# A change to a kernel

A Trainium2 kernel in Tile. Each change is traced through the code before it is run; then its result is given, and at the end why.

## The inputs

From the reference program:

~~~python
D_MODEL = 1024
BATCH = 1
SEQ = 256
DEPTH = 2
GRID_W = 64
CTX_LEN = 256
EPS = 1e-6
ROPE_BASE = 10000.0
Q_BLOCK = 128
F32 = jnp.float32
ML_HEADS = 4
ML_DH = 64
ML_W = ML_HEADS * ML_DH
ML_CHUNK = 128
ML_COLS = 4 * ML_W + 4 * ML_HEADS
MLA_HEADS = 4
MLA_Q_RANK = 192
MLA_KV_RANK = 128
MLA_NOPE = 64
MLA_ROPE = 32
MLA_V = 64
MLA_W = MLA_HEADS * MLA_V
MLA_COLS = MLA_Q_RANK + MLA_KV_RANK + MLA_ROPE
SW_HEADS = 4
SW_KV_HEADS = 2
SW_DH = 64
SW_WINDOW = 128
SW_BLOCK = 128
SW_W = SW_HEADS * SW_DH
SW_COLS = (SW_HEADS + 2 * SW_KV_HEADS) * SW_DH
LRU_W = 256
LRU_BLOCKS = 4
LRU_BW = LRU_W // LRU_BLOCKS
LRU_CONV = 4
LRU_C = 8.0
LRU_COLS = 2 * LRU_W
D_IN = ML_COLS + MLA_COLS + SW_COLS + LRU_COLS
D_MIX = ML_W + MLA_W + SW_W + LRU_W
COL_SPLITS = (ML_COLS, ML_COLS + MLA_COLS, ML_COLS + MLA_COLS + SW_COLS)
D_FF = 2816
N_EXPERTS = 8
TOP_K = 2
D_FF_EXPERT = 3584
kernel_name = 'hybrid_mlstm_mla_swa_rglru_moe_dit'
~~~

The reference program's inputs, by name, type and shape:

~~~text
x: float32 [1, 256, 1024]
c: float32 [1, 1024]
ctx: float32 [1, 256, 1024]
c_ctx: float32 [1024]
ada_w: float32 [2, 1024, 6144]
ada_b: float32 [2, 6144]
norm_mix: float32 [2, 1024]
norm_ffn: float32 [2, 1024]
w_in: float32 [2, 1024, 2416]
w_out: float32 [2, 1024, 1024]
ml_gate_b: float32 [2, 16]
ml_out_norm: float32 [2, 256]
mla_q_norm: float32 [2, 192]
mla_w_uq: float32 [2, 192, 384]
mla_kv_norm: float32 [2, 128]
mla_w_ukv: float32 [2, 128, 512]
mla_q_gain: float32 [2, 96]
mla_k_gain: float32 [2, 96]
sw_q_gain: float32 [2, 64]
sw_k_gain: float32 [2, 64]
sw_sink: float32 [2, 4]
lru_conv_w: float32 [2, 4, 256]
lru_conv_b: float32 [2, 256]
lru_wa: float32 [2, 2, 4, 64, 64]
lru_ba: float32 [2, 2, 256]
lru_wx: float32 [2, 2, 4, 64, 64]
lru_bx: float32 [2, 2, 256]
lru_lam: float32 [2, 2, 256]
ffn_w13: float32 [1, 1024, 5632]
ffn_w2: float32 [1, 2816, 1024]
moe_router: float32 [1, 1024, 8]
moe_router_b: float32 [1, 8]
moe_w13: float32 [1, 8, 1024, 7168]
moe_w2: float32 [1, 8, 3584, 1024]
~~~

## The kernel

This version passes the check below. Parts that the changes do not touch are left out, as marked.

~~~python
from contextlib import ExitStack, contextmanager
from itertools import chain
import numpy as np
import concourse.bass as bass
import concourse.tile as tile
from concourse import mybir
F32 = mybir.dt.float32
F32R = mybir.dt.float32r
I32 = mybir.dt.int32
AF = mybir.ActivationFunctionType
OP = mybir.AluOpType
AX = mybir.AxisListType
PSUM = bass.MemoryType.PSUM
D = 1024
KD = 8
NT = 512
CT, LT = slice(0, 256), slice(256, 512)
SEGS = (CT, LT)
EPS = 1e-6
D_FF = 2816
FE = 3584
NE = 8
CONST_COLS = {
# ... lines 24 to 28 left out
OFF, SPAN = {}, {}
# ... lines 30 to 36 left out
NCONST = _o
def shape_constants():
    c = np.zeros((128, NCONST), np.float32)
    def put(name, a):
        _, _, o, w = OFF[name]
        c[:a.shape[0], o:o + w] = a
# ... lines 43 to 52 left out
    def rope(dim):
        nf = dim // 4
        fr = (np.float32(10000.0) ** (-np.arange(nf, dtype=np.float32) / np.float32(nf))).astype(np.float32)
        cs = np.ones((4, 128, dim), np.float32)
        sn = np.zeros((4, 128, dim), np.float32)
        for h, q in enumerate((rows, cols)):
            a = q.astype(np.float32)[:, None] * fr[None, :]
            co, si = np.cos(a), np.sin(a)
            o = h * dim // 2
            cs[2:, :, o:o + dim // 2] = np.concatenate([co, co], 1).reshape(2, 128, -1)
            sn[2:, :, o:o + dim // 2] = np.concatenate([-si, si], 1).reshape(2, 128, -1)
        return [x.transpose(1, 0, 2).reshape(128, -1) for x in (cs, sn)]
    for n, dim in (("mla", 32), ("swa", 64)):
        cs, sn = rope(dim)
# ... lines 67 to 77 left out
    put("iota", np.tile(np.arange(320), (128, 1)))
    put("idx8", np.tile(np.arange(8), (128, 1)))
    put("rev8", np.tile(8 - np.arange(8), (128, 1)))
    put("tri8", np.tile((np.arange(8)[None, :] < np.arange(8)[:, None]).reshape(1, 64), (128, 1)))
    return c
class Parts:
    def __init__(self, tiles, n):
        self.tiles, self.n = tiles, n
    def __getitem__(self, ix):
        _, k, *rest = ix
        return self.tiles[k // self.n][(slice(None), k % self.n, *rest)]
class Net:
    def __init__(self, tc, I, out, dbg=None, stage=99):
        self.tc, self.nc, self.I, self.out, self.dbg, self.stage = tc, tc.nc, I, out, dbg or {}, stage
        self.es = ExitStack()
        self.cp = self.es.enter_context(tc.tile_pool(name="const", bufs=1))
        self.cst = {}
        self.n = self.nsplit = self.pool_lo = 0
    @contextmanager
    def psum(self, name, **tags):
        with self.tc.tile_pool(name=name, bufs=1, space=PSUM) as self.ps:
            self.banks = tags
            yield
    def dump(self, name, ap, rows=None):
        if name in self.dbg:
            dst = self.dbg[name]
            self.nc.sync.dma_start(dst, ap)
    def C(self, name):
        g, o, _, w = OFF[name]
        return self.cst[g][:, o:o + w]
    def load_consts(self, group, mk):
        a, b = SPAN[group]
        self.cst[group] = mk("c_" + group, (128, b - a))
        self.nc.scalar.dma_start(self.cst[group], self.I["consts"][:, a:b])
    def bank(self, tag="A"):
        self.n += 1
        if tag not in self.banks:
            tag = next(iter(self.banks))
        return self.ps.tile([128, 512], F32, name=f"bank{tag}{self.n}", tag=tag, bufs=self.banks[tag])
    def load_w(self, shape, name, *parts):
        r = self.wp.tile(shape, F32, name=name, tag="raw", bufs=self.nraw)
        for d, src in parts:
            self.nc.sync.dma_start(d(r), src)
        return r
    def split_w(self, raw, shape, name):
        n = shape[1] // 2
        sh = [128, n, shape[2]]
        his, los = [], []
        with self.tc.high_priority(offset=self.ahead):
            for i in range(2):
                src = raw[:, i * n:(i + 1) * n]
                hi = self.wp.tile(sh, F32R, name=name + "h", tag="whi", bufs=self.nhl)
                lo = self.wp.tile(sh, F32R, name=name + "l", tag="wlo", bufs=self.nhl)
# ... lines 131 to 135 left out
                los.append(lo)
        return Parts(his, n), Parts(los, n)
    def raw(self, name, shape):
        return self.wp.tile(list(shape), F32, name=name, tag="raw", bufs=self.nraw)
    def weights(self, shape, name, src):
        with self.tc.high_priority(offset=self.ahead):
            r = self.load_w(shape, name, (lambda t: t, src))
        return self.split_w(r, shape, name)
    def setup(self):
        nc, cp, I = self.nc, self.cp, self.I
        self.load_consts("base", lambda n, s: cp.tile(list(s), F32, name=n))
# ... lines 147 to 149 left out
        nc.gpsimd.memset(p2, 1.0)
        rr = lambda a: a.rearrange("(r p) -> r p", p=128)
        q = nc.scalar
        q.dma_start(p2[0:8], I["c"].rearrange("o (r p) -> (o r) p", p=128))
        q.dma_start(p2[8:16], rr(I["c_ctx"]))
        for l in range(2):
# ... lines 156 to 158 left out
            q.dma_start(p1[o + 16:o + 64], rr(I["ada_b"][l]))
        f = lambda a: a.flatten_outer_dims()
        g = nc.gpsimd
        g.dma_start(p2[16:32], I["lru_conv_w"].rearrange("l j (c p) -> (l j c) p", p=128))
        g.dma_start(p2[32:36], I["lru_conv_b"].rearrange("l (c p) -> (l c) p", p=128))
        g.dma_start(p2[36:44], I["lru_ba"].rearrange("l d (c p) -> (l d c) p", p=128))
        g.dma_start(p2[44:52], I["lru_bx"].rearrange("l d (c p) -> (l d c) p", p=128))
        g.dma_start(p2[52:60], I["lru_lam"].rearrange("l d (c p) -> (l d c) p", p=128))
        g.dma_start(p2[60:64], I["ml_out_norm"].rearrange("l (c p) -> (l c) p", p=128))
        g.dma_start(p2[64:66], I["mla_kv_norm"])
        g.dma_start(p2[66:68], I["mla_q_norm"][:, 0:128])
        g.dma_start(p2[68:70, 0:64], I["mla_q_norm"][:, 128:192])
        g.dma_start(p2[70:72, 0:64], I["mla_q_gain"][:, 0:64])
        g.dma_start(p2[72:74, 0:64], I["mla_k_gain"][:, 0:64])
        g.dma_start(p2[74:76, 96:112], I["ml_gate_b"])
        self.pc1 = cp.tile([128, 128], F32, name="pc1")
        self.pc2 = cp.tile([128, 128], F32, name="pc2")
        for src, dst in ((p2, self.pc2), (p1, self.pc1)):
            b = self.bank()
            nc.tensor.transpose(b[:, 0:128], src, self.ident)
            nc.vector.tensor_copy(dst, b[:, 0:128])
        self.eps = cp.tile([128, 1], F32, name="eps")
        nc.vector.memset(self.eps, EPS)
        self.rowp = cp.tile([128, 2, 196], F32, name="rowp")
        o = 0
        for n, a, w in (("sw_q_gain", 0, 64), ("sw_k_gain", 0, 64), ("mla_q_gain", 64, 32), ("mla_k_gain", 64, 32),
                        ("sw_sink", 0, 4)):
            s = I[n][:, a:a + w]
            g.dma_start(self.rowp[:, :, o:o + w],
                        bass.AP(tensor=s.tensor, offset=s.offset, ap=[[0, 128], [s.shape[1] if a == 0 and w in (64, 4) else 96, 2], [1, w]]))
            o += w
        sl = cp.tile([128, 16], F32, name="sl")
        c16 = self.pc2[:, 0:16]
        nc.scalar.activation(sl, c16, AF.Exp, scale=-1.0)
        nc.vector.tensor_scalar(sl, sl, 1.0, None, op0=OP.add)
        nc.vector.reciprocal(sl, sl)
        nc.vector.tensor_tensor(sl, sl, c16, op=OP.mult)
        self.stat = cp.tile([128, 8, 4], F32R, name="stat")
        slv = sl.rearrange("p (s k) -> p k s", s=2)
        nc.scalar.activation(self.stat[:, :, 0:2], slv, AF.Copy)
        nc.vector.tensor_tensor(self.stat[:, :, 2:4], slv, self.stat[:, :, 0:2].bitcast(F32), op=OP.subtract)
        self.sl = sl
        self.mod = [cp.tile([128, 48, 2], F32, name=f"mod{l}") for l in range(2)]
        self.amod = {}
    def load_x(self):
        nc, cp = self.nc, self.cp
        self.xT = [cp.tile([128, NT], F32, name=f"xT{k}") for k in range(KD)]
        srcs = [self.I["ctx"], self.I["x"]]
        raws = []
        for s in range(2):
            raws.append(self.load_w([128, 2, D], f"xin{s}", (lambda t: t, srcs[s].rearrange("o (t p) d -> p (o t) d", p=128))))
        for k in range(KD):
            b = self.bank()
            for t in range(4):
                nc.tensor.transpose(b[:, t * 128:(t + 1) * 128], raws[t // 2][:, t % 2, k * 128:(k + 1) * 128], self.ident)
            if k % 2:
                nc.scalar.activation(self.xT[k], b, AF.Copy)
            else:
                nc.vector.tensor_copy(self.xT[k], b)
    def ada_src(self, l, n, u):
        return self.I["ada_w"][l, u * 512:(u + 1) * 512, n * 512:(n + 1) * 512].rearrange("(k p) c -> p k c", p=128)
    def ada_bias(self, l, n):
        o = l * 64 + 16 + 4 * n
        return self.pc1[:, o:o + 4].unsqueeze(2)
    def ada_chunk(self, l, n):
        nc = self.nc
        b = self.bank()
        for u in range(2):
            hi, lo = self.weights([128, 4, 512], "ada", self.ada_src(l, n, u))
            for k in range(4):
                for i, w in enumerate((hi, lo)):
                    nc.tensor.matmul(b[0:4], lhsT=self.stat[:, u * 4 + k, :], rhs=w[:, k, :],
                                     start=(u == 0 and k == 0 and i == 0), stop=(u == 1 and k == 3 and i == 1))
        row = self.wp.tile([4, 512], F32, name="adarow", tag="adat", bufs=1)
        nc.scalar.activation(row, b[0:4], AF.Copy)
        b2 = self.bank()
        for j in range(4):
            nc.tensor.matmul(b2[:, 2 * j:2 * j + 2], lhsT=row[:, j * 128:(j + 1) * 128],
                             rhs=self.C("sel4")[0:4], start=True, stop=True)
        nc.vector.tensor_tensor(self.mod[l][:, 4 * n:4 * n + 4, :], b2[:, 0:8].rearrange("p (j s) -> p j s", s=2),
                                self.ada_bias(l, n).to_broadcast([128, 4, 2]), op=OP.add)
    def ada_vec(self, l, n, mk, segs=(0, 1), pool_segs=()):
        nc = self.nc
        acc = mk("adaacc", (128, 2, 512))
        for u in range(2):
            r = mk("adav", (128, 4, 512))
            nc.sync.dma_start(r, self.ada_src(l, n, u))
            for k in range(4):
                for m in segs:
                    sc = self.sl[:, 8 * m + 4 * u + k:8 * m + 4 * u + k + 1]
                    a = acc[:, m]
                    first = u == 0 and k == 0
                    if m in pool_segs:
                        t = a
                        if not first:
                            t = mk("adat", (128, 512))
                        nc.gpsimd.tensor_scalar(t, r[:, k], sc, 1.0, op0=OP.mult, op1=OP.mult)
                        if not first:
                            nc.gpsimd.tensor_tensor(a, a, t, op=OP.add)
                    elif first:
                        nc.vector.tensor_scalar(a, r[:, k], sc, None, op0=OP.mult)
                    else:
                        nc.vector.scalar_tensor_tensor(a, r[:, k], sc, a, op0=OP.mult, op1=OP.add)
        m0, ns = segs[0], len(segs)
        with self.tc.high_priority():
            b = self.bank("C")
            for j in range(4):
                for m in segs:
                    nc.tensor.matmul(b[:, 2 * j + m:2 * j + m + 1], lhsT=acc[:, m, j * 128:(j + 1) * 128],
                                     rhs=self.C("ones")[:, 0:1], start=True, stop=True)
            nc.vector.tensor_tensor(self.mod[l][:, 4 * n:4 * n + 4, m0:m0 + ns],
                                    b[:, 0:8].rearrange("p (j s) -> p j s", s=2)[:, :, m0:m0 + ns],
                                    self.ada_bias(l, n).to_broadcast([128, 4, ns]), op=OP.add)
            if l == 1 and n >= 10:
                b = self.bank("C")
                nc.tensor.matmul(b, lhsT=self.C("ones"), rhs=acc[:, 0], start=True, stop=True)
                s = self.g2row[:, (n - 10) * 512:(n - 9) * 512]
                nc.vector.tensor_tensor(s, b, s, op=OP.add)
    def scale_mod(self, l, which, ns=2):
        a = self.cp.tile([128, 8, 2], F32, name=f"am{l}{which}")
        o = 8 + 24 * which
        g = self.pc1[:, l * 64 + 8 * which:l * 64 + 8 * which + 8].unsqueeze(2).to_broadcast([128, 8, ns])
        self.nc.vector.scalar_tensor_tensor(a[:, :, 0:ns], self.mod[l][:, o:o + 8, 0:ns], 1.0, g, op0=OP.add, op1=OP.mult)
        self.amod[l, which] = a
    def make_h(self, l, which, mk, segs=(0, 1)):
        nc = self.nc
        c0, c1 = (0 if 0 in segs else 256), 512
        w = c1 - c0
        t0 = c0 // 128
        acc = mk("sqa", F32)
        for k in range(KD):
            sq = acc if k == 0 else mk("sq", F32)
            nc.scalar.activation(sq[:, :w], self.xT[k][:, c0:c1], AF.Square)
            if k:
                (nc.gpsimd if k < KD - 1 else nc.vector).tensor_tensor(acc[:, :w], acc[:, :w], sq[:, :w], op=OP.add)
        b = self.bank()
        for t in range(w // 128):
            nc.tensor.matmul(b[:, t:t + 1], lhsT=acc[:, t * 128:(t + 1) * 128], rhs=self.C("ones")[:, 0:1], start=True, stop=True)
        rc = self.sm(f"rc{l}{which}", (128, 4))
        self.rstd(rc[:, t0:], b[:, 0:4 - t0], D)
        rs = self.bank()
        dg = mk("dgr", F32)
        for t in range(t0, 4):
            nc.vector.tensor_scalar(dg[:, t * 128:(t + 1) * 128], self.ident, rc[:, t:t + 1], None, op0=OP.mult)
        nc.tensor.matmul(rs[:, c0:], lhsT=self.C("ones"), rhs=dg[:, c0:], start=True, stop=True)
        a = self.amod[l, which]
        sh = 24 * which
        hh, hl = [], []
        for k in range(KD):
            h = mk(f"hh{k}", F32R)
            lo = mk(f"hl{k}", F32R)
            hA = mk("hA", F32)
            for s in segs:
                m = 1 - s
                c = SEGS[s]
                nc.vector.scalar_tensor_tensor(hA[:, c], self.xT[k][:, c], a[:, k, m:m + 1], rs[:, c], op0=OP.mult, op1=OP.mult)
                shc = self.mod[l][:, sh + k, m:m + 1]
                nc.scalar.activation(h[:, c], hA[:, c], AF.Identity, bias=shc)
                nc.vector.scalar_tensor_tensor(lo[:, c], hA[:, c], shc, h[:, c].bitcast(F32), op0=OP.add, op1=OP.subtract)
            hh.append(h)
            hl.append(lo)
        return hh, hl
    def mm3(self, out, whi, wlo, hhi, hlo, start, stop):
        t = self.nc.tensor
        t.matmul(out, lhsT=whi, rhs=hhi, start=start, stop=False)
        t.matmul(out, lhsT=whi, rhs=hlo, start=False, stop=False)
        t.matmul(out, lhsT=wlo, rhs=hhi, start=False, stop=stop)
    N2, N6 = 31, 7
    def T2(self, name, dt=F32, shape=(128, NT)):
        return self.mp.tile(list(shape), dt, name=name, tag="t2", bufs=self.N2)
    def T6(self, name, shape):
        return self.mp.tile(list(shape), F32, name=name, tag="t6", bufs=self.N6)
    def win_unit(self, l, segs, name):
        W = sum(w for _, _, w in segs)
        with self.tc.high_priority(offset=self.ahead):
            r = self.load_w([128, 8, W], name,
                            *[(lambda t, o=o, w=w: t[:, :, o:o + w],
                               self.I["w_in"][l, :, c:c + w].rearrange("(k p) c -> p k c", p=128)) for o, c, w in segs])
        return self.split_w(r, [128, 8, W], name)
    def proj_T(self, w, a, b, c0=0):
        hi, lo = w
        bk = self.bank()
        for k in range(KD):
            self.mm3(bk[0:b - a, c0:], hi[:, k, a:b], lo[:, k, a:b], self.hh[k][:, c0:], self.hl[k][:, c0:],
                     k == 0, k == KD - 1)
        return bk
    def proj_N(self, w, t, W):
        hi, lo = w
        bk = self.bank()
        T = self.nc.tensor
        s = slice(t * 128, (t + 1) * 128)
        for k in range(KD):
            T.matmul(bk[:, :W], lhsT=self.hh[k][:, s], rhs=hi[:, k, :], start=(k == 0), stop=False)
            T.matmul(bk[:, :W], lhsT=self.hh[k][:, s], rhs=lo[:, k, :], start=False, stop=False)
            T.matmul(bk[:, :W], lhsT=self.hl[k][:, s], rhs=hi[:, k, :], start=False, stop=(k == KD - 1))
        return bk
    def emit_y(self, i, y, c0):
        nc, mp = self.nc, self.mp
        hi = self.T2(f"yh{i}", F32R)
        lo = self.T2(f"yl{i}", F32R)
        nc.scalar.activation(hi[:, c0:], y[:, c0:], AF.Copy)
        nc.vector.tensor_tensor(lo[:, c0:], y[:, c0:], hi[:, c0:].bitcast(F32), op=OP.subtract)
        self.yh[i], self.yl[i] = hi, lo
    def rstd(self, out, ss, dim):
        V = self.nc.vector
        n = ss.shape[-1]
        x, u = (self.mp.tile([128, n], F32, name=f"nw{i}", tag=f"nw{i}", bufs=2) for i in range(2))
        yi = self.mp.tile([128, n], I32, name="nwi", tag="nwi", bufs=2)
# ... lines 367 to 374 left out
    def tables(self, l):
# ... lines 376 to 379 left out
        sw = mp.tile([128, 192], F32, name="gsw")
# ... lines 381 to 385 left out
        self.tab = mp.tile([128, 2, 4, 192], F32, name="tab")
# ... lines 387 to 390 left out
    def mlstm_gates(self, l, gs):
# ... lines 392 to 399 left out
        V = nc.vector
# ... lines 401 to 405 left out
        def scan(dst, d0, d1, init, op0, op1):
            V.tensor_tensor_scan(dst[0:32], d0(0, None), d1(0, None), init, op0=op0, op1=op1)
            r = dst[32:64]
            V.tensor_tensor_scan(r[:, CT][:, ::-1], d0(1, CT), d1(1, CT), init, op0=op0, op1=op1)
            V.tensor_tensor_scan(r[:, LT][:, ::-1], d0(1, LT), d1(1, LT), r[:, 0:1], op0=op0, op1=op1)
        def view(t):
            return lambda d, s: t[0:32] if d == 0 else t[32:64, s][:, ::-1]
        ones = lambda d, s: self.C("ones")[32 * d:32 * d + 32, 0:1].to_broadcast([32, 512 if d == 0 else 256])
        scan(bb, ones, view(lf), 0.0, OP.mult, OP.add)
        V.tensor_tensor(av, bi[0:64], bb, op=OP.subtract)
# ... lines 416 to 422 left out
        self.acol = mp.tile([128, 4, 64], F32, name="acol")
        self.emcol = mp.tile([128, 4, 64], F32, name="emcol")
# ... lines 425 to 427 left out
    def mlstm(self, l, full):
        nc, mp = self.nc, self.mp
        V = nc.vector
# ... lines 431 to 437 left out
        for h in range(4):
            hp = slice(64 * (h % 2), 64 * (h % 2) + 64)
            E = [self.T6(f"E{d}", (128, nsl, 128)) for d in range(2)]
# ... lines 441 to 488 left out
            for d in range(2):
# ... lines 490 to 497 left out
                den = mp.tile([128, nt], F32, name="den", tag="den", bufs=4)
# ... lines 499 to 504 left out
                else:
                    tmp = mp.tile([128, nt, 64], F32, name="htmp", tag="htmp", bufs=2)
# ... lines 507 to 511 left out
        ss = mp.tile([128, nt * 4], F32, name="hss")
# ... lines 513 to 525 left out
    def attend(self, i0, full, heads, sink=None):
        nc, mp = self.nc, self.mp
        V = nc.vector
# ... lines 529 to 531 left out
        for t in tt:
            nk = 2 if t < 2 else 4
            w = nk * 128
            sm = mp.tile([128, 4], F32, name="sm", tag="sm", bufs=4)
            ob = self.bank("B")
            nm = mp.tile([128, 4], F32, name="nm", tag="nm", bufs=4)
            for h, (qT, kT, vv, oc) in enumerate(heads):
# ... lines 539 to 541 left out
                if loc:
                    o = 5 - t
                    nc.tensor.matmul(b[:, o * 128:(o + 1) * 128], lhsT=self.ident,
                                     rhs=self.C("swa_m0" if t == 2 else "swa_m1"), start=False, stop=True)
                V.tensor_reduce(nm[:, h:h + 1], b[:, :w], axis=AX.X, op=OP.max)
                if sink is not None:
                    V.tensor_scalar(nm[:, h:h + 1], nm[:, h:h + 1], sink[:, h:h + 1], -1.0, op0=OP.max, op1=OP.mult)
                else:
                    V.tensor_scalar(nm[:, h:h + 1], nm[:, h:h + 1], -1.0, None, op0=OP.mult)
                P = self.T2("P")
                nc.scalar.activation(P[:, :w], b[:, :w], AF.Exp, bias=nm[:, h:h + 1], accum_out=sm[:, h:h + 1])
                bt = self.bank("B")
                for s in range(nk):
                    nc.tensor.transpose(bt[:, s * 128:(s + 1) * 128], P[:, s * 128:(s + 1) * 128], self.ident)
                PT = self.T2("PT")
# ... lines 557 to 563 left out
            if sink is not None:
                es = mp.tile([128, 4], F32, name="es", tag="es", bufs=2)
                V.tensor_tensor(es, nm, sink, op=OP.add)
                nc.scalar.activation(es, es, AF.Exp)
                V.tensor_tensor(sm, sm, es, op=OP.add)
# ... lines 569 to 584 left out
    def rope(self, dst, x, parts, t0, nf, tmp):
        nc = self.nc
        nt, nh, w = x.shape[1:]
        pr = lambda a: a.rearrange("p t h (a s f) -> p (t h a) s f", s=2, f=nf)
        nc.scalar.activation(pr(tmp), pr(x)[:, :, ::-1, :], AF.Copy)
        for a, z, o in parts:
            tb = lambda i: self.tab[:, i, t0:t0 + nt, o:o + w].unsqueeze(2).to_broadcast([128, nt, z - a, w])
            nc.gpsimd.tensor_tensor(tmp[:, :, a:z], tmp[:, :, a:z], tb(1), op=OP.mult)
            nc.vector.tensor_tensor(x[:, :, a:z], x[:, :, a:z], tb(0), op=OP.mult)
        nc.vector.tensor_tensor(dst, x, tmp, op=OP.add)
    def mla(self, l, full):
        nc, mp = self.nc, self.mp
        V = nc.vector
# ... lines 598 to 603 left out
        Q = self.T6("Q", (128, nq, 4, 96))
        K = self.T6("K", (128, 4, 4, 96))
# ... lines 606 to 620 left out
        kr = mp.tile([128, 4, 1, 32], F32, name="kr")
        V.tensor_copy(kr.rearrange("p t h c -> p (t h c)"), bk[:, 0:128])
        n1, n2 = 16, nq * 4
        ss = mp.tile([128, n1 + 2 * n2 + 4], F32, name="mss")
# ... lines 625 to 633 left out
        sq = mp.tile([128, 4, 32], F32, name="krsq")
# ... lines 635 to 638 left out
        def bc(a, z, w):
            return ss[:, a:z].unsqueeze(2).to_broadcast([128, z - a, w])
        V.tensor_tensor(Kv[:, :, 0:64], Kv[:, :, 0:64], bc(0, n1, 64), op=OP.mult)
        V.tensor_tensor(Qv[:, :, 0:64], Qv[:, :, 0:64], bc(n1, n1 + n2, 64), op=OP.mult)
# ... lines 643 to 647 left out
        self.rope(kr, kr, ((0, 1, 160),), 0, 8, mp.tile([128, 4, 1, 32], F32, name="krt"))
        nc.gpsimd.tensor_copy(K[:, :, :, 64:96], kr.to_broadcast([128, 4, 4, 32]))
        gq = mp.tile([96, 1], F32, name="gq")
        V.tensor_scalar(gq, self.pc2[0:96, 70 + l:71 + l], 96.0 ** -0.5, None, op0=OP.mult)
        heads = []
        for h in range(4):
# ... lines 654 to 662 left out
            nc.scalar.activation(kT, b[0:96], AF.Copy, scale=self.pc2[0:96, 72 + l:73 + l])
            heads.append((qT, kT, (lambda s, h=h: vm[:, s, h, :]), 64 * h))
        self.attend(2, full, heads)
    def swa(self, l, full):
        nc, mp = self.nc, self.mp
        V = nc.vector
        t0 = 0 if full else 2
        X = self.swx
# ... lines 671 to 673 left out
        ss = mp.tile([128, 24], F32, name="xss")
# ... lines 675 to 690 left out
        for kv in range(2):
            for g in range(2):
                p = slice(64 * kv, 64 * kv + 64)
                heads.append((xt[g][p], xt[2][p], (lambda s, kv=kv: self.swv[:, s, kv, :]), 64 * (2 * kv + g)))
        self.attend(4, full, heads, self.rowp[:, l, 192:196])
    def lru_params(self, l):
# ... lines 697 to 705 left out
        t = mp.tile([128, 4], F32, name="lamt")
        self.nsp = mp.tile([128, 8], F32, name="nsp")
# ... lines 708 to 714 left out
    def lru_gates(self, l):
        nc, mp = self.nc, self.mp
        V = nc.vector
        self.uc, self.sig = [], {}
        for c in range(2):
            u = self.uT[c].rearrange("p (s t) -> p s t", s=2)
            y = self.T2(f"uc{c}", shape=(128, 2, 256))
            cw = lambda j: self.pc2[:, 16 + l * 8 + j * 2 + c:17 + l * 8 + j * 2 + c]
            cb = self.pc2[:, 32 + 2 * l + c:33 + 2 * l + c]
            V.tensor_scalar(y, u, cw(2), cb, op0=OP.mult, op1=OP.add)
# ... lines 725 to 739 left out
    def lru_scan(self, l):
        nc, mp = self.nc, self.mp
        V = nc.vector
        sig, th, self.hsc = self.sig, {}, {}
        for c in range(2):
# ... lines 745 to 755 left out
            for d in range(2):
# ... lines 757 to 761 left out
                else:
                    rv = lambda x, s: x[:, s][:, ::-1]
                    V.tensor_tensor_scan(rv(h, CT), rv(a, CT), rv(b, CT), 0.0, op0=OP.mult, op1=OP.add)
                    V.tensor_tensor_scan(rv(h, LT), rv(a, LT), rv(b, LT), h[:, 0:1], op0=OP.mult, op1=OP.add)
                self.hsc[c, d] = h
    def lru_out(self, full):
        nc = self.nc
        c0 = 0 if full else 256
        cs = slice(c0, NT)
        for c in range(2):
            h = self.hsc[c, 0]
            nc.gpsimd.tensor_tensor(h[:, cs], h[:, cs], self.hsc[c, 1][:, cs], op=OP.add)
            nc.vector.tensor_tensor(h[:, cs], self.gg[c][:, cs], h[:, cs], op=OP.mult)
    def mixer(self, l, full):
        nc, mp = self.nc, self.mp
        A = nc.scalar.activation
        V = nc.vector
# ... lines 779 to 782 left out
        T = self.T2
# ... lines 784 to 836 left out
            b = self.proj_T(w, c * 128, c * 128 + 128, q0)
            t = T(f"qT{c}")
            A(t[:, q0:], b[:, q0:], AF.Copy, scale=0.125)
            self.qT.append(t)
        w = self.win_unit(l, [(0, 512, 256)], "wV")
        self.v = self.T6("v", (128, 4, 4, 65))
        nc.gpsimd.memset(self.v[:, :, :, 64:65], 1.0)
        for t in range(4):
            b = self.proj_N(w, t, 256)
            V.tensor_copy(self.v[:, t, :, 0:64], b[:, 0:256].rearrange("p (h c) -> p h c", c=64))
        self.mlstm_gates(l, tb)
        self.mlstm(l, full)
        w = self.win_unit(l, [(0, 1232, 128)], "wB")
        b = self.proj_T(w, 0, 128)
        self.ckvg, sc = T("ckvg"), T("sc")
        A(self.ckvg, b, AF.Copy, scale=self.pc2[:, 64 + l:65 + l])
        A(sc, b, AF.Square)
        b = self.bank("B")
        one = self.C("ones")[:, 0:1]
        for t in range(4):
            s = slice(t * 128, (t + 1) * 128)
            if t >= t0:
                nc.tensor.matmul(b[:, t:t + 1], lhsT=sa[:, s], rhs=one, start=True, stop=False)
                nc.tensor.matmul(b[:, t:t + 1], lhsT=sb[0:64, s], rhs=one[0:64], start=False, stop=True)
            nc.tensor.matmul(b[:, 4 + t:5 + t], lhsT=sc[:, s], rhs=one, start=True, stop=True)
        rs = self.mla_rs = mp.tile([128, 8], F32, name="mrs")
        self.rstd(rs[:, t0:4], b[:, t0:4], 192)
        self.rstd(rs[:, 4:8], b[:, 4:8], 128)
        w = self.win_unit(l, [(0, 1392, 256)], "wSq")
        self.swx = self.T6("swx", (128, 4, 6, 64))
        if not full:
            nc.gpsimd.memset(self.swx[:, 0:2, 0:4, :], 0.0)
        for t in range(t0, 4):
            b = self.proj_N(w, t, 256)
            A(self.swx[:, t, 0:4, :].rearrange("p (g k) c -> p k g c", g=2), b[:, 0:256].rearrange("p (k g c) -> p k g c", k=2, g=2), AF.Copy)
        w = self.win_unit(l, [(0, 1648, 256)], "wSk")
        self.swv = self.T2("swv", shape=(128, 4, 2, 64))
        for t in range(4):
            b = self.proj_N(w, t, 256)
            A(self.swx[:, t, 4:6, :], b[:, 0:128].rearrange("p (k c) -> p k c", k=2), AF.Copy)
            V.tensor_copy(self.swv[:, t], b[:, 128:256].rearrange("p (k c) -> p k c", k=2))
        for c in range(2):
            self.emit_y(6 + c, self.hsc[c, 0], q0)
        self.mla(l, full)
        self.swa(l, full)
    def w_out(self, l, full):
        nc = self.nc
        q0 = 0 if full else 256
        for u in range(4):
            hi, lo = self.weights([128, 8, 256], "wo", self.I["w_out"][l, :, u * 256:(u + 1) * 256].rearrange("(k p) c -> p k c", p=128))
            for j in range(2):
                m = 2 * u + j
                b = self.bank()
                for k in range(KD):
                    s = slice(j * 128, j * 128 + 128)
                    self.mm3(b[:, q0:], hi[:, k, s], lo[:, k, s], self.yh[k][:, q0:], self.yl[k][:, q0:], k == 0, k == KD - 1)
                for sg in ((0, 1) if full else (1,)):
                    c = SEGS[sg]
                    nc.vector.scalar_tensor_tensor(self.xT[m][:, c], b[:, c], self.mod[l][:, 16 + m, 1 - sg:2 - sg],
                                                   self.xT[m][:, c], op0=OP.mult, op1=OP.add)
    def ffn(self, l, fp):
        nc = self.nc
        w13, w2 = self.I["ffn_w13"][0], self.I["ffn_w2"][0]
        for f0, nf in ((0, 8), (8, 8), (16, 6)):
            uh, ul = [], []
            for p in range(nf // 2):
                c = (f0 + 2 * p) * 128
                ws = []
                for o, n in ((0, "wa"), (D_FF, "wg")):
                    ws.append(self.weights([128, 8, 256], n, w13[:, o + c:o + c + 256].rearrange("(k p) c -> p k c", p=128)))
                for j in range(2):
                    s = slice(j * 128, j * 128 + 128)
                    bs = []
                    for hi, lo in ws:
                        b = self.bank()
                        for k in range(KD):
                            self.mm3(b, hi[:, k, s], lo[:, k, s], self.hh[k], self.hl[k], k == 0, k == KD - 1)
                        bs.append(b)
                    sg = fp.tile([128, NT], F32, name="sg", tag="sg", bufs=2)
                    nc.scalar.activation(sg, bs[1], AF.Silu)
                    u = fp.tile([128, NT], F32, name="u", tag="u", bufs=2)
                    nc.vector.tensor_tensor(u, bs[0], sg, op=OP.mult)
                    hi = fp.tile([128, NT], F32R, name="uh", tag="uT", bufs=18)
                    lo = fp.tile([128, NT], F32R, name="ul", tag="uT", bufs=18)
                    nc.scalar.activation(hi, u, AF.Copy)
                    nc.vector.tensor_tensor(lo, u, hi.bitcast(F32), op=OP.subtract)
                    uh.append(hi)
                    ul.append(lo)
            for q in range(4):
                hi, lo = self.weights([128, nf, 256], "w2", w2[f0 * 128:(f0 + nf) * 128, q * 256:(q + 1) * 256]
                                      .rearrange("(k p) c -> p k c", p=128))
                for j in range(2):
                    m = 2 * q + j
                    s = slice(j * 128, j * 128 + 128)
                    b = self.bank()
                    for k in range(nf):
                        self.mm3(b, hi[:, k, s], lo[:, k, s], uh[k], ul[k], k == 0, k == nf - 1)
                    for sg in range(2):
                        c = SEGS[sg]
                        nc.vector.scalar_tensor_tensor(self.xT[m][:, c], b[:, c], self.mod[l][:, 40 + m, 1 - sg:2 - sg],
                                                       self.xT[m][:, c], op0=OP.mult, op1=OP.add)
    U2 = 29
    def S2(self, name, dt=F32, shape=(128, NT)):
        return self.mp.tile(list(shape), dt, name=name, tag="u2", bufs=self.U2)
    def sm(self, name, shape, dt=F32):
        return self.mp.tile(list(shape), dt, name=name)
    def route(self):
        nc = self.nc
        V = nc.vector
        rt = self.sm("rt", (128, 8, 8))
        nc.gpsimd.dma_start(rt, self.I["moe_router"][0].rearrange("(k p) e -> p k e", p=128))
        rb = self.sm("rb", (128, 8))
        s = self.I["moe_router_b"]
        nc.gpsimd.dma_start(rb, bass.AP(tensor=s.tensor, offset=s.offset, ap=[[0, 128], [1, 8]]))
        rh, rl = self.sm("rh", (128, 8, 8), F32R), self.sm("rl", (128, 8, 8), F32R)
        nc.scalar.activation(rh, rt, AF.Copy)
        V.tensor_tensor(rl, rt, rh.bitcast(F32), op=OP.subtract)
        lg = self.sm("lg", (128, 2, 8))
        b = self.bank()
        for t in range(2):
            c = slice(256 + t * 128, 384 + t * 128)
            o = b[:, t * 8:t * 8 + 8]
            for k in range(KD):
                nc.tensor.matmul(o, lhsT=self.hh[k][:, c], rhs=rh[:, k], start=(k == 0), stop=False)
                nc.tensor.matmul(o, lhsT=self.hh[k][:, c], rhs=rl[:, k], start=False, stop=False)
                nc.tensor.matmul(o, lhsT=self.hl[k][:, c], rhs=rh[:, k], start=False, stop=(k == KD - 1))
        b8 = lambda a: a.unsqueeze(1).to_broadcast([128, 2, 8])
        c8 = lambda a: a.unsqueeze(2).to_broadcast([128, 2, 8])
        V.tensor_tensor(lg, b[:, 0:16].rearrange("p (t e) -> p t e", e=8), b8(rb), op=OP.add)
        rev = self.C("rev8")
        m = self.sm("m12", (128, 2, 2))
        oh = [self.sm(f"oh{i}", (128, 2, 8)) for i in range(2)]
        tm, mx = self.sm("tm8", (128, 2, 8)), self.sm("mx", (128, 2))
        for i in range(2):
            V.tensor_reduce(m[:, i], lg, axis=AX.X, op=OP.max)
            V.tensor_tensor(tm, lg, c8(m[:, i]), op=OP.is_equal)
            V.tensor_tensor(tm, tm, b8(rev), op=OP.mult)
            V.tensor_reduce(mx, tm, axis=AX.X, op=OP.max)
            V.tensor_tensor(oh[i], b8(rev), c8(mx), op=OP.is_equal)
            if i == 0:
                V.scalar_tensor_tensor(lg, oh[0], -3.0e38, lg, op0=OP.mult, op1=OP.add)
        g = self.sm("g12", (128, 2, 2))
        V.tensor_tensor(g[:, 1], m[:, 1], m[:, 0], op=OP.subtract)
        nc.scalar.activation(g[:, 1], g[:, 1], AF.Exp)
        V.tensor_scalar(g[:, 0], g[:, 1], 1.0, None, op0=OP.add)
        V.reciprocal(g[:, 0], g[:, 0])
        V.tensor_tensor(g[:, 1], g[:, 1], g[:, 0], op=OP.mult)
        inf = self.sm("inf", (128, 3, 2, 8))
        V.tensor_tensor(inf[:, 0], oh[0], oh[1], op=OP.add)
        b = self.bank()
        ones = self.C("ones")
        mk = inf[:, 0]
        for t in range(2):
            nc.tensor.matmul(b[:, 0:8], lhsT=ones, rhs=mk[:, t], start=(t == 0), stop=(t == 1))
        nc.tensor.matmul(b[:, 8:16], lhsT=self.C("utri"), rhs=mk[:, 0], start=True, stop=True)
        nc.tensor.matmul(b[:, 16:24], lhsT=ones, rhs=mk[:, 0], start=True, stop=False)
        nc.tensor.matmul(b[:, 16:24], lhsT=self.C("utri"), rhs=mk[:, 1], start=False, stop=True)
        cp = self.sm("cntpos", (128, 24))
        V.tensor_copy(cp, b[:, 0:24])
# ... lines 996 to 1064 left out
    def gather(self, blocks):
        nc = self.nc
        W = sum(64 if hv else 128 for _, _, hv in blocks)
        G = self.mp.tile([128, 2, 256], F32R, name="G", tag="G", bufs=2)
        o = 0
        res = []
        for r, base, hv in blocks:
# ... lines 1072 to 1075 left out
            gt = self.mp.tile([128, 256], F32R, name="GT", tag="GT", bufs=5)
            b = self.bank("B")
            for t in range(2):
                src = G[:, t, o:o + n].bitcast(F32)
                if hv:
                    g2 = self.mp.tile([128, 2, 64], F32, name="g2", tag="g2", bufs=2)
# ... lines 1082 to 1085 left out
            x = self.mp.tile([128, 8, 1 if hv else 2, 128], F32R, name="xe", tag="xs" if hv else "xe", bufs=3 if hv else 2)
            res.append(dict(r=r, hv=hv, o=o, n=n, gt=gt, x=x))
            o += n
        for k in range(KD):
# ... lines 1090 to 1095 left out
            for i, q in enumerate(res):
# ... lines 1097 to 1100 left out
                else:
                    nc.vector.tensor_copy(dst, src)
        return res
    def passes(self, out, x, hv, hi, lo, start, stop):
        t = self.nc.tensor
        if hv:
            t.matmul(out, lhsT=x[0], rhs=hi, start=start, stop=False)
            t.matmul(out, lhsT=x[0], rhs=lo, start=False, stop=stop)
        else:
            t.matmul(out, lhsT=x[0], rhs=hi, start=start, stop=False)
            t.matmul(out, lhsT=x[0], rhs=lo, start=False, stop=False)
            t.matmul(out, lhsT=x[1], rhs=hi, start=False, stop=stop)
    def up(self, blocks, j):
        nc = self.nc
        V = nc.vector
# ... lines 1116 to 1164 left out
    def down(self, blocks, q, st):
        hi, lo = self.weights([128, 2, D], "w2", self.I["moe_w2"][0][bass.ds(self.reg[blocks[0]["r"]], 1), q * 256:(q + 1) * 256, :]
                              .rearrange("o (k p) c -> p (o k) c", p=128))
        if q == 0:
            st[:] = [[self.bank("B") for _ in range(2)] for _ in blocks]
        for bl, ys in zip(blocks, st):
            u = bl["u"][q // 2]
            for k in range(2):
                for c in range(2):
                    s = slice(c * 512, c * 512 + 512)
                    self.passes(ys[c], [x[:, 2 * (q % 2) + k] for x in u], bl["hv"], hi[:, k, s], lo[:, k, s],
                                q == 0 and k == 0, q == 13 and k == 1)
    def scatter(self, blocks, st):
        nc = self.nc
        V = nc.vector
        r0 = blocks[0]["r"]
        for c in range(2):
            ys = []
            for y in st:
                yh, yl = self.S2("yh", F32R), self.S2("yl", F32R)
                nc.scalar.activation(yh, y[c], AF.Copy)
                V.tensor_tensor(yl, y[c], yh.bitcast(F32), op=OP.subtract)
                ys.append((yh, yl))
            for t in range(2):
                b = self.bank("B")
                for i, bl in enumerate(blocks):
                    g = bl["gt"][:, t * 128:(t + 1) * 128]
                    nc.tensor.matmul(b, lhsT=g, rhs=ys[i][0], start=(i == 0), stop=False)
                    nc.tensor.matmul(b, lhsT=g, rhs=ys[i][1], start=False, stop=(i == len(blocks) - 1))
                a = self.acc[t][c]
                V.scalar_tensor_tensor(a, b, self.inf[:, 2, t, r0:r0 + 1], a, op0=OP.mult, op1=OP.add)
    def expert(self, blocks):
        st = []
        for j in range(7):
            yield self.up(blocks, j)
        for q in range(14):
            if q == 13:
                self.down(blocks, q, st)
                yield self.scatter(blocks, st)
            else:
                self.down(blocks, q, st)
                if q == 0:
                    self.turn(blocks)
                yield
    def moe(self):
        nc = self.nc
        self.route()
        self.tokens()
        a = self.gather([(0, 0, False), (0, 128, True), (5, 0, True)])
        b = self.gather([(6, 0, True), (1, 0, False)])
        big = self.expert(a[0:2])
        few = chain(self.expert(a[2:3]), self.expert(b[0:1]))
        for _ in big:
            for _ in range(2):
                next(few, None)
        todo = b[1:2]
        for nxt in ((2, 3), (4, 7), ()):
            for i, x in enumerate(todo):
                last = i == len(todo) - 1
                for j, _ in enumerate(self.expert([x])):
                    if last and j == 12 and nxt:
                        todo = self.gather([(r, 0, r > 4) for r in nxt])
        more = nc.values_load(self.pi[0:1, 8:9], min_val=0, max_val=1,
                              skip_runtime_bounds_check_because="a comparison's result")
        with self.tc.If(more > 0):
            for r, base, hv in ((0, 192, True), (1, 128, False), (2, 128, True), (5, 64, True), (6, 64, True)):
                for _ in self.expert(self.gather([(r, base, hv)])):
                    pass
        out = self.out
        for t in range(2):
            for c in range(2):
                a = self.acc[t][c]
                nc.vector.tensor_tensor(a, a, self.g2row[:, c * 512:(c + 1) * 512], op=OP.mult)
                nc.vector.tensor_tensor(a, a, self.xt[t][c], op=OP.add)
                nc.sync.dma_start(out[t * 128:(t + 1) * 128, c * 512:(c + 1) * 512], a)
    def ada_mix(self, name, shape):
        if name == "adav":
            return self.raw(name, shape)
        return self.wp.tile(list(shape), F32, name=name, tag=name, bufs=1)
    def ffn_h(self, fp):
        return lambda n, dt: fp.tile([128, NT], dt, name=n, tag="t2", bufs=21)
    def run(self):
        tc = self.tc
        pool = tc.tile_pool
        self.g2row = self.cp.tile([128, D], F32, name="g2row")
        s = self.I["ada_b"]
        self.nraw, self.nhl, self.ahead = 3, 4, 400
        with pool(name="weights", bufs=1) as self.wp:
            with pool(name="mix0", bufs=1) as self.mp, self.psum("pmix0", A=3, B=4, C=1):
                self.setup()
                self.nc.gpsimd.dma_start(self.g2row, bass.AP(tensor=s.tensor, offset=s.offset + 6 * D + 5 * D, ap=[[0, 128], [1, D]]))
                self.load_x()
                for n in range(4):
                    self.ada_chunk(0, n)
                self.scale_mod(0, 0)
                self.load_consts("mix", self.sm)
                self.hh, self.hl = self.make_h(0, 0, self.T2)
                self.mixer(0, True)
                for n in range(4, 12):
                    self.ada_vec(0, n, self.ada_mix, pool_segs=(1,))
                self.ahead = 0
                if "y" in self.dbg:
                    self.dump_y("y")
                self.w_out(0, True)
            self.ahead = 400
            self.scale_mod(0, 1)
            with pool(name="ffn0", bufs=1) as fp, pool(name="ffn0s", bufs=1) as self.mp, self.psum("pffn", A=7, C=1):
                self.hh, self.hl = self.make_h(0, 1, self.ffn_h(fp))
                self.ffn(0, fp)
                for n in range(12):
                    self.ada_vec(1, n, lambda nm, sh: fp.tile(list(sh), F32, name=nm, tag=nm, bufs=2), (0, 1) if n < 4 else (0,), (1,))
                self.scale_mod(1, 0)
                self.scale_mod(1, 1, 1)
            with pool(name="mix1", bufs=1) as self.mp, self.psum("pmix1", A=3, B=5):
                self.load_consts("mix", self.sm)
                self.hh, self.hl = self.make_h(1, 0, self.T2)
                self.mixer(1, False)
                if "y1" in self.dbg:
                    self.dump_y("y1", 256)
                self.w_out(1, False)
        if self.stage >= 3:
            self.nraw, self.nhl, self.pool_lo = 4, 4, 6
            with pool(name="wmoe", bufs=1) as self.wp, pool(name="moe", bufs=1) as self.mp, self.psum("pmoe", A=8):
                self.load_consts("moe", self.sm)
                self.hh, self.hl = self.make_h(1, 1, self.S2, (1,))
                self.moe()
        self.es.close()
    def dump_y(self, name, c0=0):
        for k in range(8):
            t = self.T2("t")
            self.nc.vector.tensor_tensor(t[:, c0:], self.yh[k][:, c0:].bitcast(F32), self.yl[k][:, c0:].bitcast(F32), op=OP.add)
            self.nc.sync.dma_start(self.dbg[name][k][:, c0:], t[:, c0:])
def kernel(**inputs):
    import concourse.bacc as bacc
    from concourse.bass_utils import run_bass_kernel_spmd
    nc = bacc.Bacc("TRN2", target_bir_lowering=False, num_devices=1)
    arrays = {k: np.ascontiguousarray(v) for k, v in inputs.items()}
    arrays["consts"] = shape_constants()
    I = {k: nc.dram_tensor(f"in_{k}_dram", a.shape, mybir.dt.from_np(a.dtype), kind="ExternalInput").ap()
         for k, a in arrays.items()}
    out = nc.dram_tensor("out_0_dram", (256, D), F32, kind="ExternalOutput").ap()
    with tile.TileContext(nc) as tc:
        Net(tc, I, out).run()
    r = run_bass_kernel_spmd(nc, [{f"in_{k}_dram": a for k, a in arrays.items()}], core_ids=[0])
    return r.results[0]["out_0_dram"].reshape(1, 256, D)
~~~

## The check

Each version is built for the chip and then run in the instruction-level simulator with its race detector on. The run must end, and the outputs must be finite and agree with the reference within bounds. A version can fail by a data race, a semaphore race, a deadlock, NaN or inf, wrong values, a read of memory that it has not written, or a refusal by the build. The simulator fills memory that was never written with NaN and refuses most reads of bytes that still belong to an earlier tile. Tile gives a tile its slot at its first write; tiles of one tag take their slots in the order in which the code first writes them, while other ready work may be reordered; a deadlock over slots is found when the kernel is built.

## Change 1, to the kernel above

~~~diff
--- before.py
+++ after.py
@@ -220,9 +220,9 @@
     def ada_bias(self, l, n):
         o = l * 64 + 16 + 4 * n
         return self.pc1[:, o:o + 4].unsqueeze(2)
-    def ada_chunk(self, l, n):
+    def ada_chunk(self, l, n, tag="A"):
         nc = self.nc
-        b = self.bank()
+        b = self.bank(tag)
         for u in range(2):
             hi, lo = self.weights([128, 4, 512], "ada", self.ada_src(l, n, u))
             for k in range(4):
@@ -231,7 +231,7 @@
                                      start=(u == 0 and k == 0 and i == 0), stop=(u == 1 and k == 3 and i == 1))
         row = self.wp.tile([4, 512], F32, name="adarow", tag="adat", bufs=1)
         nc.scalar.activation(row, b[0:4], AF.Copy)
-        b2 = self.bank()
+        b2 = self.bank(tag)
         for j in range(4):
             nc.tensor.matmul(b2[:, 2 * j:2 * j + 2], lhsT=row[:, j * 128:(j + 1) * 128],
                              rhs=self.C("sel4")[0:4], start=True, stop=True)
@@ -1237,10 +1237,6 @@
                 nc.vector.tensor_tensor(a, a, self.g2row[:, c * 512:(c + 1) * 512], op=OP.mult)
                 nc.vector.tensor_tensor(a, a, self.xt[t][c], op=OP.add)
                 nc.sync.dma_start(out[t * 128:(t + 1) * 128, c * 512:(c + 1) * 512], a)
-    def ada_mix(self, name, shape):
-        if name == "adav":
-            return self.raw(name, shape)
-        return self.wp.tile(list(shape), F32, name=name, tag=name, bufs=1)
     def ffn_h(self, fp):
         return lambda n, dt: fp.tile([128, NT], dt, name=n, tag="t2", bufs=21)
     def run(self):
@@ -1260,8 +1256,8 @@
                 self.load_consts("mix", self.sm)
                 self.hh, self.hl = self.make_h(0, 0, self.T2)
                 self.mixer(0, True)
-                for n in range(4, 12):
-                    self.ada_vec(0, n, self.ada_mix, pool_segs=(1,))
+                for n in range(4, 10):
+                    self.ada_chunk(0, n, "C")
                 self.ahead = 0
                 if "y" in self.dbg:
                     self.dump_y("y")
@@ -1271,8 +1267,11 @@
             with pool(name="ffn0", bufs=1) as fp, pool(name="ffn0s", bufs=1) as self.mp, self.psum("pffn", A=7, C=1):
                 self.hh, self.hl = self.make_h(0, 1, self.ffn_h(fp))
                 self.ffn(0, fp)
+                mk = lambda nm, sh: fp.tile(list(sh), F32, name=nm, tag=nm, bufs=2)
+                for n in (10, 11):
+                    self.ada_vec(0, n, mk)
                 for n in range(12):
-                    self.ada_vec(1, n, lambda nm, sh: fp.tile(list(sh), F32, name=nm, tag=nm, bufs=2), (0, 1) if n < 4 else (0,), (1,))
+                    self.ada_vec(1, n, mk, (0, 1) if n < 4 else (0,))
                 self.scale_mod(1, 0)
                 self.scale_mod(1, 1, 1)
             with pool(name="mix1", bufs=1) as self.mp, self.psum("pmix1", A=3, B=5):
~~~

### Trace

1. Hunks in order.
 - `ada_bias` is context. `ada_chunk(self, l, n, tag="A")` gains a tag, and its first bank becomes `self.bank(tag)`.
 - `b2 = self.bank(tag)`: the second PSUM bank takes the same tag.
 - `ada_mix` is removed. It allocated "adav" from tag raw, and "adaacc" and "adat" from `self.wp`.
 - mix0: `for n in range(4, 12): self.ada_vec(0, n, self.ada_mix, pool_segs=(1,))` becomes `for n in range(4, 10): self.ada_chunk(0, n, "C")`. It touches banks C, tags raw, whi, wlo and adat, and `mod[0]`.
 - ffn0: after `self.ffn(0, fp)`, `ada_vec(0, n, mk)` runs for n = 10 and 11. The layer-1 loop uses the same `mk` and loses `pool_segs`. It touches fp tags adaacc and adav, bank C, and `mod[0]`, `mod[1]` and `g2row`.

2. Bank C in mix0 is `self.psum("pmix0", A=3, B=4, C=1)`, so `bank("C")` finds the tag and there is one slot. The question is whether two banks per chunk can deadlock on one slot.
 - For n=4, `b` receives 2 x 4 x 2 = 16 matmuls into `b[0:4]`, then `nc.scalar.activation(row, b[0:4], AF.Copy)` is its last reader.
 - `b2` is first written by the matmul with `lhsT=row[...]`, which already depends on that copy, so `b` is free by then.
 - `b2` is last read by the `tensor_tensor` into `mod`, and n=5's `b` takes the slot after it.
 - n=9 ends the same way. No cycle is formed: each holder's last reader needs only what came earlier.

3. Accumulation in that bank. The first matmul has `start=(u == 0 and k == 0 and i == 0)` and the rest accumulate over the same 512 columns; only one group is open.
 - In `b2`, four groups have `start=True, stop=True` on disjoint column pairs. Each start clears the bits of the bank, but by the Trainium skill's PSUM page `first_mm` clears bits and not data, and no group here adds afterwards. All four results stay.
 - Only columns 0:8 are read, and j = 0..3 writes 0:2, 2:4, 4:6 and 6:8. All eight are written on 128 partitions, since `row[:, j * 128:(j + 1) * 128]` gives M = 128.

4. Weight slots for the chunks. Each chunk calls `self.weights([128, 4, 512], ...)` for u = 0, 1.
 - One raw tile is 4 x 512 x 4 = 8192 bytes, the same as the [128, 8, 256] tiles of `w_out`.
 - `split_w` makes two hi and two lo tiles of [128, 2, 512], 4096 bytes each, as [128, 4, 256] is. So the slot sizes of raw, whi and wlo do not grow.
 - With nhl = 4, u = 0 uses two slots of each tag and u = 1 the other two. n=5 u=0 waits for the matmuls of n=4 u=0, which need only `self.stat` and those weights.
 - The priority offset 400 may bring the loads forward. Slots of one tag are still first written in code order, and the mixer's weights precede these. Their consumers do not wait for a later chunk. Some lines of `split_w` are left out and nothing is guessed about them.

5. Tag adat in wp: `row` is [4, 512], one slot. Previously `ada_mix` put a [128, 512] tile there, the same bytes per partition. adaacc in wp disappears, so the space shrinks. In fp, `mk("adat", ...)` is now never reached, because `if m in pool_segs` is false for `pool_segs=()`, so that space shrinks too.
 The call site of `ada_mix` went with it: no printed line still names it.

6. Coverage of `mod[0]`, a tile `[128, 48, 2]`, per chunk columns 4n to 4n+3.
 - n = 0..3 writes 0:16 before `scale_mod(0, 0)`, which reads 8:16; `make_h(0, 0)` reads 0:8. Closed.
 - n = 4..9 writes 16:40 within mix0.
 - `w_out(0, True)` reads `16 + m`, m = 0..7, so 16:24, from n = 4 and 5. Closed.
 - `scale_mod(0, 1)` has o = 8 + 24 = 32 and reads 32:40, from n = 8 and 9. Closed.
 - `make_h(0, 1)` has sh = 24 and reads 24:32, from n = 6 and 7. Closed.
 - `ffn(0, fp)` reads `self.mod[l][:, 40 + m, 1 - sg:2 - sg]`, m = 0..7, so 40:48. These are n = 10 and 11.

7. The question is who writes columns 40:48 before `ffn`.
 - The first loop writes n = 0..3, the changed loop stops at n = 9 (last column 39), and `setup` only allocates `self.mod` in its printed lines, with `cp.tile`.
 - The sole writers are `for n in (10, 11): self.ada_vec(0, n, mk)`, and they come after `self.ffn(0, fp)` in code order.
 - First use: f0 = 0, q = 0, j = 0, so m = 0; sg = 0 reads `mod[0][:, 40, 1:2]` as the scalar of `scalar_tensor_tensor(self.xT[0][:, c], b[:, c], ...)`.

8. Could the scheduler bring the later write forward, since `ada_vec` uses `high_priority()`? Tile records dependencies by the order in which the code issues accesses. The read in `ffn` stands first, so the later write to the same columns is a write after read and must wait for it. Priority cannot undo that edge. The read gets the original bytes on every schedule.

9. What the bytes are. `mod[0]` comes from the "const" pool with bufs=1, opened first and held to the end in `self.es`; each tile has its own name and so its own tag. No earlier tile has held this space, so a refusal over another tile's bytes does not apply. The tile itself has been written in columns 0:40, so it has its slot. Columns 40:48 hold the simulator's fill, NaN.
 The op is (b * NaN) + xT = NaN. So `xT[0][:, 0:256]` becomes NaN at the first pass, and with sg = 1 columns 256:512 too. By q = 3 all eight xT tiles are NaN, and two more passes over f0 keep them so. Layer 1's `make_h` squares them, so rstd and h follow, and the output cannot be finite if the run gets that far.

10. Remaining places. In ffn0, acc is two slots of [128, 2, 512] and adav two of [128, 4, 512]; each iteration releases them through its matmuls and Vector reads. With `pool_segs` empty, both segments run on VectorE: first `tensor_scalar(..., None, op0=OP.mult)`, then `scalar_tensor_tensor`, with SBUF operands and [128, 1] scalars, legal there. For n >= 4 with l = 1 only m = 0 runs, and `m0, ns` = 0, 1 matches `[:, :, 0:1]`. `bank("C")` exists in pffn with C=1, and at l = 1, n >= 10 the second C bank follows the Vector read of the first. Nothing here fails earlier.

11. Weighing: PSUM, slots and coverage of 0:40 hold. The certain fault is the late gate vector of the layer-0 FFN: NaN enters `xT` in the first w2 accumulation on every schedule. A report worded as an unwritten read is possible, but the described behaviour is a NaN fill. The forecast is that the run fails with NaN.

Verdict before the run: it produces NaN or inf (chance of passing: 2 in 100).

### Result

The version read memory that it had not written, or went out of bounds.

~~~text
RuntimeError: Attempt to read data for sbuf tensor mod0_117 (id: 16) accessed memory that's uninitialized
~~~

## Trying a fix

Step 7 found it: mod0 in the message is mod[0], whose columns 40:48 ffn(0, fp) reads before n = 10 and 11 write them. The message gives no columns. The repair needs both calls before ffn; ffn0 keeps them out of mix0.

~~~diff
--- before.py
+++ after.py
@@ -1267,8 +1267,8 @@
             with pool(name="ffn0", bufs=1) as fp, pool(name="ffn0s", bufs=1) as self.mp, self.psum("pffn", A=7, C=1):
                 self.hh, self.hl = self.make_h(0, 1, self.ffn_h(fp))
-                self.ffn(0, fp)
                 mk = lambda nm, sh: fp.tile(list(sh), F32, name=nm, tag=nm, bufs=2)
                 for n in (10, 11):
                     self.ada_vec(0, n, mk)
+                self.ffn(0, fp)
                 for n in range(12):
                     self.ada_vec(1, n, mk, (0, 1) if n < 4 else (0,))
~~~

The two calls write columns 40:48 for both segments before any read by ffn, so each read becomes a read after write. Tags, buffer counts and space of fp stay the same, and bank C is separate from the A banks of ffn. What remains is an altered schedule, or a numeric fault that the stopped run hid; the matmul chunks already serve n = 0 to 3, so the pass is likely. Chance of passing: 91 in 100.

The patched version passed the check.

The run confirms that the patch cures the fault; the patched version was not run on a chip. It gives up only the place after `ffn` for these two calls. "The repair needs both calls before ffn" is false: `ffn` reads columns 40:48 only in its w2 loop, so a place inside it ahead of `for q in range(4)` also serves. No printed line shows another reader placed before its writer.

## Why change 1 failed

Dependencies follow code order, so a later write cannot feed an earlier read, and `high_priority` only reorders ready work. Tile draws these dependencies from each tile's accesses in the order in which the code issues them; the check's text adds only that other ready work may be reordered. In the kernel before the change, `range(4, 12)` in mix0 wrote columns 16 to 47 ahead of `ffn`. A chip would be harmed (not run): `xT` would be updated with whatever SBUF held in place of the gate.

The trace in hindsight. The cause was right, the predicted symptom was not: the run stopped at an uninitialized read, not at a NaN. Steps 6 and 7 decided it, and both hold.

Step 9 is false in "So `xT[0][:, 0:256]` becomes NaN at the first pass": the read of `mod[0]` is refused, so nothing spreads. Step 11 is false in "the run fails with NaN", and likewise in "NaN enters `xT` in the first w2 accumulation on every schedule"; the right value is a refused unwritten read, which the check lists as its own failure. Step 11 had named that report as possible, and the message settles it.

Step 4 left part of `split_w` open, but the verdict did not rest on it. No second fault was named, and the pass of the patched version shows none.

To carry over. When the computation of a parameter vector is moved later, list its columns per chunk and find the first reader of each range in code order; a writer placed after that reader cannot serve it. When the missing bytes of an SBUF tile were never written and a VectorE operand reads them, expect the checker to refuse the read itself before any NaN spreads.
